# A change to a kernel

A Trainium2 kernel in Tile for eight cores. Each change is traced through the code before it is run; then its result is given, and at the end why.

## The inputs

From the reference program:

~~~python
D_MODEL = 1024
BATCH = 1
SEQ = 1024
DEPTH = 1
CHUNK = 64
N_META = 16
N_PAD = CHUNK - N_META
WINDOW = 128
WINDOW_CHUNKS = WINDOW // CHUNK
HEAD_DIM = 64
N_Q_HEADS = 8
N_KV_HEADS = 2
Q_PER_KV = N_Q_HEADS // N_KV_HEADS
ATTN_WIDTH = N_Q_HEADS * HEAD_DIM
KV_WIDTH = N_KV_HEADS * HEAD_DIM
POOL_WIDTH = D_MODEL // 2
POOL_WINDOWS = (2, 4, 8, 16)
N_POOL_GROUPS = len(POOL_WINDOWS)
POOL_GROUP = POOL_WIDTH // N_POOL_GROUPS
MAX_POOL = max(POOL_WINDOWS)
N_BRANCHES = 2
IN_WIDTH = ATTN_WIDTH + 2 * KV_WIDTH + POOL_WIDTH + N_BRANCHES * D_MODEL
REL_BUCKETS = 32
REL_MAX_DIST = 128
N_GROUPS = 4
EXPERTS_PER_GROUP = 4
N_EXPERTS = N_GROUPS * EXPERTS_PER_GROUP
TOP_K_INNER = 2
D_EXPERT = 256
EPS = 1e-6
NEG_INF = -1e30
kernel_name = "hybrid_swa_sink_pool_hmoe_block"
_drawn_inputs = setup_float32
def setup_float32(seed: int = 0) -> dict:
    key = jax.random.key(0)
    ks = jax.random.split(key, 21)
    nrm = lambda k, shape, s: jax.random.normal(k, shape, jnp.float32) * s
    return {
        "x": nrm(ks[0], (BATCH, SEQ, D_MODEL), 1.0),
        "meta_tokens": nrm(ks[1], (N_META, D_MODEL), 1.0),
        "rel_bias": nrm(ks[2], (REL_BUCKETS, N_Q_HEADS), 0.5),
        "attn_norm_g": 1.0 + nrm(ks[3], (DEPTH, D_MODEL), 0.05),
        "w_in": nrm(ks[4], (DEPTH, D_MODEL, IN_WIDTH), D_MODEL ** -0.5),
        "b_in": nrm(ks[5], (DEPTH, IN_WIDTH), 0.02),
        "sinks": nrm(ks[6], (DEPTH, N_Q_HEADS), 1.0),
        "pool_w": nrm(ks[7], (DEPTH, N_POOL_GROUPS, POOL_GROUP, POOL_GROUP), POOL_GROUP ** -0.5),
        "pool_scale": 1.0 + nrm(ks[8], (DEPTH, POOL_WIDTH), 0.1),
        "w_attn_out": nrm(ks[9], (DEPTH, ATTN_WIDTH, D_MODEL), ATTN_WIDTH ** -0.5),
        "w_pool_out": nrm(ks[10], (DEPTH, POOL_WIDTH, D_MODEL), POOL_WIDTH ** -0.5),
        "w_o": nrm(ks[11], (DEPTH, D_MODEL, D_MODEL), D_MODEL ** -0.5),
        "ffn_norm_g": 1.0 + nrm(ks[12], (DEPTH, D_MODEL), 0.05),
        "w_router_group": nrm(ks[13], (DEPTH, D_MODEL, N_GROUPS), D_MODEL ** -0.5),
        "b_router_group": nrm(ks[14], (DEPTH, N_GROUPS), 0.01),
        "w_router_expert": nrm(ks[15], (DEPTH, D_MODEL, N_EXPERTS), D_MODEL ** -0.5),
        "b_router_expert": nrm(ks[16], (DEPTH, N_GROUPS, EXPERTS_PER_GROUP), 0.01),
        "w_gate": nrm(ks[17], (DEPTH, N_EXPERTS, D_MODEL, D_EXPERT), D_MODEL ** -0.5),
        "w_up": nrm(ks[18], (DEPTH, N_EXPERTS, D_MODEL, D_EXPERT), D_MODEL ** -0.5),
        "w_down": nrm(ks[19], (DEPTH, N_EXPERTS, D_EXPERT, D_MODEL), D_EXPERT ** -0.5),
        "final_norm_g": 1.0 + nrm(ks[20], (D_MODEL,), 0.05),
    }
def setup_float32(seed=0):
    import zlib
    import numpy as np
    out = dict(_drawn_inputs(seed))
    spreads = {}
    factors = {'b_in': 2.845, 'sinks': 8.0, 'b_router_group': 5.399, 'b_router_expert': 6.189}
    for name, (base, spread) in spreads.items():
        noise = np.random.default_rng([zlib.crc32(name.encode()), seed]).standard_normal(out[name].shape)
        drawn = base * np.exp(spread * noise) if base else spread * noise
        out[name] = jnp.asarray(drawn.astype(out[name].dtype))
    for name, factor in factors.items():
        out[name] = (out[name] * factor).astype(out[name].dtype)
    return out
def setup_inputs():
    return {k: jnp.asarray(v).astype(jnp.bfloat16) for k, v in setup_float32(0).items()}
~~~

## The kernel

This version passes the check below.

~~~python
import numpy as np
import ml_dtypes
import concourse.bass as bass
from concourse import mybir
from concourse.libnrt import PhysicalAddress, get_dma_mask_from_physical, logical_to_physical_core_id
BF = mybir.dt.bfloat16
F32 = mybir.dt.float32
U32 = mybir.dt.uint32
ACT = mybir.ActivationFunctionType
ALU = mybir.AluOpType
AX = mybir.AxisListType
GROUPS = [list(range(8))]
CAP = 32
LIM = CAP
MORE = min(256 // (LIM + 1), 16)
NEG = -1.0e30
EPS = 1e-6
TINY = 2.0 ** -64
D = 1024
def input_shard_spec():
    return {}
def _bucket(rel):
    n = abs(rel)
    f = n if n < 8 else 7 + sum(n >= t for t in (8, 12, 16, 23, 32, 46, 64, 91))
    return f + (16 if rel > 0 else 0)
FW = 191 + 2 * 79
def _bias_onehots():
    tab = np.zeros((8, 32, FW), np.float32)
    for r in range(8):
        for m in range(191):
            tab[r, _bucket(m - 127), m] = 1.0
        for half in range(2):
            for m in range(79):
                tab[r, _bucket(m - 15 - 64 * (2 * r + 1 + half)), 191 + 79 * half + m] = 1.0
    return tab.astype(ml_dtypes.bfloat16)
def _consts():
    c = np.zeros((128, 457), np.float32)
    c[:, 440:456] = 4 + np.arange(16)[None, :] // 4
    c[:, 456] = 1.0
    c[:, 0:128] = np.eye(128)
    c[:, 128:256] = np.triu(np.ones((128, 128)), 1) - 64.0 * np.eye(128)
    c[:, 256:256 + CAP] = np.arange(CAP)[None, :] - 64.0
    c[:, 256 + LIM:256 + CAP] = 1000.0
    c[:, 288:304] = np.arange(16)[None, :]
    c[:, 304:312] = (np.arange(128)[:, None] // 16) == np.arange(8)[None, :]
    for p in range(128):
        c[p, 312 + (p // 64) * 64 + 63 - p % 64] = 1.0
    return c.astype(ml_dtypes.bfloat16)
def kernel(tc, ins, outs):
    nc = tc.nc
    out = outs[0]
    V, S, G, T = nc.vector, nc.scalar, nc.gpsimd, nc.tensor
    cst_d = nc.inline_tensor(_consts(), name="cst_tab")
    oh_d = nc.inline_tensor(_bias_onehots(), name="oh_tab")
    flag = np.zeros((8, 128, 2), np.float32)
    flag[0, :, 0] = 1.0
    flag[0, :, 1] = NEG
    flag_d = nc.inline_tensor(flag.astype(ml_dtypes.bfloat16), name="flag_tab")
    pid = nc.sync.partition_id()
    with tc.sbuf_pool(name="wp", bufs=1) as wp, tc.sbuf_pool(name="sb", bufs=1) as sb, \
            tc.tile_pool(name="dr", bufs=1, space=bass.MemoryType.DRAM) as dr, \
            tc.psum_pool(name="pp", bufs=8) as pp:
        p1_cm = tc.sbuf_pool(name="p1", bufs=1)
        p1 = p1_cm.__enter__()
        def ps(name):
            return pp.tile([128, 512], F32, name=name, tag="ps")
        def psb(name):
            return pp.tile([128, 1024], BF, name=name, tag="ps")
        def st(shape, dt, name, **kw):
            return sb.tile(shape, dt, name=name, **kw)
        def s1(shape, dt, name, **kw):
            return p1.tile(shape, dt, name=name, **kw)
        cst = st([128, 457], BF, "cst")
        ident = cst[:, 0:128]
        utri = cst[:, 128:256]
        iotac = cst[:, 256:288]
        iota16 = cst[:, 288:304]
        hmask = cst[:, 304:312]
        flip = cst[:, 312:440]
        igrp = cst[:, 440:456]
        onec = cst[:, 456:457]
        xa = st([128, D], BF, "xa")
        xb = st([80, D], BF, "xb", tag="xb")
        win_v = ins["w_in"][0].rearrange("(p k) n -> p k n", k=8)
        wqkv = wp.tile([128, 8, 768], BF, name="wqkv", tag="w_a")
        wpool = wp.tile([128, 8, 512], BF, name="wpool", tag="w_b")
        wg1 = p1.tile([128, 8, 1024], BF, name="wg1")
        wg2 = p1.tile([128, 8, 1024], BF, name="wg2")
        wao = p1.tile([128, 4, D], BF, name="wao")
        wpo = p1.tile([128, 4, D], BF, name="wpo")
        wo = wp.tile([128, 8, D], BF, name="wo")
        wde = wp.tile([128, 2, 2, D], BF, name="wde")
        oh = s1([32, FW], BF, "oh")
        relb = st([32, 8], BF, "relb")
        brow = s1([1, 3328], BF, "brow")
        rb = st([128, 20], BF, "rb")
        ag = st([128, 8], BF, "ag")
        fl = st([128, 2], BF, "fl")
        pw = s1([128, 4, 128], BF, "pw")
        x2 = ins["x"][0]
        prow = st([1, 2588], BF, "prow")
        wr = st([128, 8, 20], BF, "wr")
        wrg = s1([128, 8, 4], BF, "wrg")
        wre = s1([128, 8, 16], BF, "wre")
        xs = [st([128, 8, 4, CAP], BF, "xs%d" % q) for q in range(4)]
        xr = [st([128, 8, 4, CAP], BF, "xr%d" % q) for q in range(4)]
        yr = [[st([128, D], BF, "yr%d%d" % (j, t)) for t in range(2)] for j in range(2)]
        ys = [[st([128, D], BF, "ys%d%d" % (j, t)) for t in range(2)] for j in range(2)]
        every = [st([128, 7, 512], BF, "every%d" % n) for n in range(2)]
        S.dma_start(out=cst[:], in_=cst_d[:, :])
        S.dma_start(out=xb[0:16, :], in_=ins["meta_tokens"][:, :])
        S.dma_start(out=ag[:], in_=ins["attn_norm_g"][0].rearrange("(p k) -> p k", k=8))
        S.dma_start(out=brow[:], in_=ins["b_in"][:, :])
        S.dma_start(out=prow[:, 0:1024], in_=ins["ffn_norm_g"][:, :])
        nc.sync.dma_start(out=xa[:], in_=x2[bass.ds(pid * 128, 128), :])
        nc.sync.dma_start(out=xb[16:80, :], in_=x2[bass.ds(((pid + 7) % 8) * 128 + 64, 64), :])
        nc.sync.dma_start(out=wqkv[:, :, 512:768], in_=win_v[:, :, 512:768])
        nc.sync.dma_start(out=oh[:], in_=oh_d[bass.ds(pid, 1), :, :].rearrange("o b n -> (o b) n"))
        nc.sync.dma_start(out=relb[:], in_=ins["rel_bias"][:, :])
        nc.sync.dma_start(out=fl[:], in_=flag_d[bass.ds(pid, 1), :, :].rearrange("o b n -> (o b) n"))
        nc.sync.dma_start(out=wqkv[:, :, 0:512], in_=win_v[:, :, 0:512])
        E = mybir.EngineType
        order = tc.manual_schedule(engines={E.PE, E.Activation, E.DVE, E.Pool, E.SP})
        order.__enter__()
        zt = st([128, 512], BF, "zt")
        V.memset(zt[:], 0.0)
        ones = st([1, 208], BF, "ones")
        V.memset(ones[:], 1.0)
        mhalf = st([128, 1], F32, "mhalf")
        V.memset(mhalf[:], -0.5)
        for q in range(2):
            V.memset(every[q][:].rearrange("p r f -> p (r f)").bitcast(U32), 0)
        def warm(name, n):
            wu = ps(name)
            for i in range(n):
                T.matmul(wu[:], lhsT=zt[:, 0:128], rhs=zt[:], start=True, stop=True)
        warm("wu0", 9)
        cols = {}
        for nm, lo in (("vps", 640), ("kps", 512)):
            cols[nm] = ps(nm)
            T.matmul(cols[nm][:, 0:208], lhsT=brow[:, lo:lo + 128], rhs=ones[:], start=True, stop=False, skip_group_check=True)
        qps0 = ps("qps0")
        for i in range(2):
            T.matmul(qps0[:, 128 * i:128 * i + 128], lhsT=brow[:, 128 * i:128 * i + 128], rhs=ones[:, 0:128], start=True, stop=False,
                     skip_group_check=True)
        warm("wu00", 5)
        sq2 = st([128, D], BF, "sq2")
        hg = st([128, D], BF, "hg")
        sq, sqb = sq2, hg[0:80, :]
        uT = s1([128, 8, 208], BF, "uT")
        ssa = st([128, 1], F32, "ssa")
        ssb = st([80, 1], F32, "ssb")
        rna = st([128, 1], F32, "rna")
        rnb = st([80, 1], F32, "rnb")
        xna = s1([128, D], BF, "xna")
        xnb = s1([80, D], BF, "xnb")
        ag32 = st([128, 8], F32, "ag32")
        V.tensor_scalar(ag32[:], ag[:], 32.0, None, ALU.mult)
        S.activation(sq[:], xa[:], ACT.Square, accum_out=ssa[:])
        G.dma_start(out=prow[:, 1556:1564], in_=ins["sinks"][:, :])
        G.dma_start(out=prow[:, 1536:1540], in_=ins["b_router_group"][:, :])
        G.dma_start(out=prow[:, 1540:1556], in_=ins["b_router_expert"][:, :, :].rearrange("o g e -> o (g e)"))
        G.dma_start(out=prow[:, 1024:1536], in_=ins["pool_scale"][:, :])
        G.tensor_scalar(rna[:], ssa[:], EPS * D, None, ALU.add)
        G.tensor_tensor(rna[:], rna[:], mhalf[:], ALU.pow)
        V.tensor_scalar(xna[:], xa[:], rna[:], None, ALU.mult)
        S.activation(sqb, xb[:], ACT.Square, accum_out=ssb[:])
        G.tensor_scalar(rnb[:], ssb[:], EPS * D, None, ALU.add)
        G.tensor_tensor(rnb[:], rnb[:], mhalf[0:80, :], ALU.pow)
        G.dma_start(out=prow[:, 1564:2588], in_=ins["final_norm_g"][:].unsqueeze(0))
        flf = st([128, 2], F32, "flf")
        flm = st([128, 1], F32, "flm")
        G.tensor_copy(flf[:], fl[:])
        G.tensor_scalar(flm[:], fl[:, 0:1], -1.0, 1.0, ALU.mult, ALU.add)
        btab = s1([128, 8, 145], BF, "btab")
        fps = ps("fps")
        T.matmul(fps[0:8, 0:FW], lhsT=relb[:], rhs=oh[:], start=True, stop=True)
        fsb = s1([8, FW], BF, "fsb")
        S.copy(fsb[:], fps[0:8, 0:FW])
        fdr = dr.tile([8, FW], BF, name="fdr")
        nc.sync.dma_start(out=wpool[:], in_=win_v[:, :, 768:1280])
        nc.sync.dma_start(out=fdr[:], in_=fsb[:])
        nc.sync.dma_start(out=pw[:], in_=ins["pool_w"][0].rearrange("g c e -> c g e"))
        nc.sync.dma_start(out=wg1[:, :, 0:512], in_=win_v[:, :, 1280:1792])
        fa = fdr[:]
        for hf in range(2):
            rows = slice(64 * hf, 64 * hf + 64)
            nc.sync.dma_start(out=btab[rows, :, 0:16],
                              in_=bass.AP(fa.tensor, fa.offset + 191 + 79 * hf, [[1, 64], [FW, 8], [1, 16]]))
        nc.sync.dma_start(out=btab[0:64, :, 16:144], in_=bass.AP(fa.tensor, fa.offset, [[1, 64], [FW, 8], [1, 128]]))
        nc.sync.dma_start(out=wg1[:, :, 512:1024], in_=win_v[:, :, 1792:2304])
        nc.sync.dma_start(out=wao[:], in_=ins["w_attn_out"][0].rearrange("(t p) n -> p t n", p=128))
        nc.sync.dma_start(out=wg2[:, :, 0:512], in_=win_v[:, :, 2304:2816])
        nc.sync.dma_start(out=wpo[:], in_=ins["w_pool_out"][0].rearrange("(t p) n -> p t n", p=128))
        nc.sync.dma_start(out=wg2[:, :, 512:1024], in_=win_v[:, :, 2816:3328])
        wo_v = ins["w_o"][0].rearrange("(k p) n -> p k n", p=128)
        for k0, k1 in ((0, 4), (4, 6), (6, 8)):
            nc.sync.dma_start(out=wo[:, k0:k1], in_=wo_v[:, k0:k1])
        nc.sync.dma_start(out=wrg[:], in_=ins["w_router_group"][0].rearrange("(k p) n -> p k n", p=128))
        nc.sync.dma_start(out=wre[:], in_=ins["w_router_expert"][0].rearrange("(k p) n -> p k n", p=128))
        pt = {}
        def turn_x(nm, xn, n):
            pt[nm] = [psb("pt%s%d" % (nm, q)) for q in range(2)]
            xv = xn[:].rearrange("t (p k) -> t k p", k=8)
            for k in range(8):
                T.transpose(pt[nm][k // 4][:, k % 4 * n:(k % 4 + 1) * n], xv[:, k, :], ident[0:n, 0:n])
        def put_u(nm, n, lo, q):
            ks = slice(4 * q, 4 * q + 4)
            V.tensor_tensor(uT[:, ks, lo:lo + n], pt[nm][q][:, 0:4 * n].rearrange("p (k t) -> p k t", k=4),
                            ag32[:, ks].unsqueeze(2).to_broadcast([128, 4, n]), ALU.mult)
        fg = sb.tile([128, D], BF, name="fg")
        bpf = []
        def spread_fg(q):
            bpf.append(ps("bpf"))
            T.matmul(bpf[q][:], lhsT=ones[:, 0:128], rhs=prow[:, 512 * q:512 * q + 512], start=True, stop=True)
        turn_x("a", xna, 128)
        spread_fg(0)
        warm("wu1", 1)
        V.tensor_scalar(xnb[:], xb[:], rnb[:], None, ALU.mult)
        put_u("a", 128, 80, 0)
        for k in range(4, 8):
            S.mul(uT[:, k, 80:208], pt["a"][1][:, (k - 4) * 128:(k - 3) * 128], ag32[:, k:k + 1])
        turn_x("b", xnb, 80)
        spread_fg(1)
        warm("wu2", 2)
        put_u("b", 80, 0, 0)
        put_u("b", 80, 0, 1)
        for q in range(2):
            S.mul(fg[:, 512 * q:512 * q + 512], bpf[q][:], 32.0)
        hd = s1([128, 8, 16], BF, "hd")
        hd2 = s1([128, 8, 16], BF, "hd2")
        uTp = s1([128, 8, 16], BF, "uTp")
        G.tensor_scalar(hd[:], uT[:, :, 0:16], flf[:, 0:1], None, ALU.mult)
        G.tensor_scalar(hd2[:], uT[:, :, 64:80], flm[:], None, ALU.mult)
        G.tensor_tensor(uTp[:], hd[:], hd2[:], ALU.add)
        def spread(dst, src, n, mul):
            bp = ps("bp")
            T.matmul(bp[:, 0:n], lhsT=ones[:, 0:128], rhs=src, start=True, stop=True)
            S.mul(dst, bp[:, 0:n], mul)
        def column(name, lo):
            o = cols[name]
            for k in range(8):
                T.matmul(o[:, 0:208], lhsT=wqkv[:, k, lo:lo + 128], rhs=uT[:, k, :], start=False, stop=(k == 7), skip_group_check=True)
            return o
        vps = column("vps", 640)
        kps = column("kps", 512)
        vT = s1([128, 208], BF, "vT")
        vTm = s1([128, 8, 16], BF, "vTm")
        S.copy(vT[:], vps[:, 0:208])
        G.tensor_copy(vTm[:], vT[:, 0:16].unsqueeze(1).to_broadcast([128, 8, 16]))
        kT = s1([128, 208], BF, "kT")
        kTs = s1([128, 208], BF, "kTs")
        V.tensor_copy(kT[:], kps[:, 0:208])
        S.copy(kTs[0:64, :], kps[64:128, 0:208])
        S.copy(kTs[64:128, :], kps[0:64, 0:208])
        qT = s1([128, 4, 128], BF, "qT")
        for i in range(4):
            if i % 2 == 0:
                qps = ps("qps2") if i else qps0
            o = qps[:, i % 2 * 128:i % 2 * 128 + 128]
            for k in range(8):
                T.matmul(o, lhsT=wqkv[:, k, 128 * i:128 * i + 128], rhs=uT[:, k, 80:208], start=(i >= 2 and k == 0), stop=(i < 2 and k == 7),
                         skip_group_check=True)
            if i >= 2:
                T.matmul(o, lhsT=brow[:, 128 * i:128 * i + 128], rhs=ones[:, 0:128], start=False, stop=True, skip_group_check=True)
            if i % 2:
                S.mul(qT[:, i - 1:i + 1], qps[:, 0:256].rearrange("p (i t) -> p i t", i=2), 0.125)
        sps = ps("sps")
        T.matmul(sps[:, 0:28], lhsT=ones[:, 0:128], rhs=prow[:, 1536:1564], start=True, stop=True)
        for g in range(4):
            T.matmul(sps[:, 32 + g:33 + g], lhsT=prow[:, 1024 + 128 * g:1152 + 128 * g], rhs=ones[:, 0:1],
                     start=True, stop=True, skip_group_check=True)
        pscol = st([128, 4], F32, "pscol")
        V.tensor_copy(rb[:, 0:4], sps[:, 0:4])
        V.tensor_scalar(rb[:, 4:20], sps[:, 4:20], TINY, None, ALU.mult)
        V.tensor_scalar(pscol[:], sps[:, 32:36], 0.5, None, ALU.mult)
        V.tensor_copy(btab[:, :, 144:145], sps[:, 20:28].unsqueeze(2))
        vwp = psb("vwp")
        for c in range(2):
            T.transpose(vwp[:, 128 * c:128 * c + 128], vT[:, 16 + 64 * c:144 + 64 * c], ident)
        T.transpose(vwp[:, 256:384], vTm[:].rearrange("p a b -> p (a b)"), ident)
        vw = s1([128, 2, 128], BF, "vw")
        V.tensor_copy(vw[:], vwp[:, 0:256].rearrange("p (c n) -> p c n", c=2))
        vmb = s1([128, 8, 64], BF, "vmb")
        for g in range(2):
            V.tensor_tensor(vmb[:, 4 * g:4 * g + 4, :],
                            vwp[:, 256 + 64 * g:320 + 64 * g].unsqueeze(1).to_broadcast([128, 4, 64]),
                            hmask[:, 4 * g:4 * g + 4].unsqueeze(2).to_broadcast([128, 4, 64]), ALU.mult)
        dT = s1([128, 4, 128], BF, "dT")
        pooled = []
        def pool_in(g):
            pps = ps("pps%d" % g)
            for k in range(8):
                T.matmul(pps[:, 16:144], lhsT=wpool[:, k, 128 * g:128 * g + 128], rhs=uT[:, k, 80:208], start=(k == 0), stop=(k == 7),
                         skip_group_check=True)
            for k in range(8):
                T.matmul(pps[:, 0:16], lhsT=wpool[:, k, 128 * g:128 * g + 128], rhs=uTp[:, k, :], start=(k == 0), stop=(k == 7),
                         skip_group_check=True)
            p0 = s1([128, 144], F32, "pool%d_0" % g)
            (S.copy if g % 2 else V.tensor_copy)(p0[:], pps[:, 0:144])
            cur, sh = p0, 1
            while sh < 2 << g:
                nx = s1([128, 144], F32, "pool%d_%d" % (g, sh))
                lo = 2 * sh - 1
                G.tensor_tensor(nx[:, lo:144], cur[:, lo:144], cur[:, lo - sh:144 - sh], ALU.add)
                cur, sh = nx, sh * 2
            pooled.append((cur, p0))
        for g in range(4):
            pool_in(g)
        th = {}
        def gate(br, n):
            wg = (wg1, wg2)[br]
            gp = ps("gp%d%d" % (br, n))
            for k in range(8):
                T.matmul(gp[:], lhsT=uT[:, k, 80:208], rhs=wg[:, k, 512 * n:512 * n + 512], start=(k == 0), stop=False)
            lo = 1280 + 1024 * br + 512 * n
            T.matmul(gp[:], lhsT=ones[:, 0:128], rhs=brow[:, lo:lo + 512], start=False, stop=True)
            t_ = s1([128, 512], F32, "th%d%d" % (br, n), tag="th", bufs=3)
            S.activation(t_[:], gp[:], ACT.Tanh, scale=0.5)
            th[br, n] = t_
        S.copy(btab[64:128, :, 16:80], btab[0:64, :, 16:80])
        V.tensor_copy(btab[64:128, :, 80:144], btab[0:64, :, 80:144])
        V.tensor_scalar(btab[0:64, :, 16:80], btab[0:64, :, 16:80], flf[0:64, 1:2], None, ALU.add)
        gate(0, 0)
        pe = s1([128, 8, 145], BF, "pe")
        nmx = st([128, 8], F32, "nmx")
        ssum = st([128, 8], F32, "ssum")
        rs = st([128, 8], F32, "rs")
        pn = s1([128, 8, 128], BF, "pn")
        pm = s1([128, 8, 16], BF, "pm")
        rsv = rs[:].rearrange("p (g s) -> p g s", g=2)
        ssv = ssum[:].rearrange("p (g s) -> p g s", g=2)
        def normalise(g):
            gs = slice(4 * g, 4 * g + 4)
            V.reciprocal(rsv[:, g], ssv[:, g])
            V.tensor_tensor(pn[:, gs], pe[:, gs, 16:144], rs[:, gs].unsqueeze(2).to_broadcast([128, 4, 128]), ALU.mult)
            V.tensor_tensor(pm[:, gs], pe[:, gs, 0:16], rs[:, gs].unsqueeze(2).to_broadcast([128, 4, 16]), ALU.mult)
        for b in range(4):
            g, s = b // 2, b % 2
            h0 = 4 * g + s
            kk = kT if s == g else kTs
            rw = slice(64 * s, 64 * s + 64)
            sp = ps("sp%d" % b)
            T.matmul(sp[:, 0:290], lhsT=flip, rhs=btab[:, h0:h0 + 3:2, :], start=True, stop=False, skip_group_check=True)
            for hh in range(2):
                for c in range(2):
                    lq = qT[rw, 2 * g + hh, 64 * c:64 * c + 64]
                    rows = slice(64 * c, 64 * c + 64)
                    b0 = hh * 145
                    last = hh == 1 and c == 1
                    T.matmul(sp[rows, b0:b0 + 16], lhsT=lq, rhs=kk[rw, 0:16], start=False, stop=False, skip_group_check=True)
                    T.matmul(sp[rows, b0 + 16:b0 + 144], lhsT=lq, rhs=kk[rw, 16 + 64 * c:144 + 64 * c],
                             start=False, stop=last, skip_group_check=True)
            V.tensor_reduce(nmx[:, h0:h0 + 3:2], sp[:, 0:290].rearrange("p (h c) -> p h c", h=2), AX.X, ALU.max, negate=True)
            for hh in range(2):
                h = h0 + 2 * hh
                S.activation(pe[:, h, :], sp[:, hh * 145:(hh + 1) * 145], ACT.Exp, bias=nmx[:, h:h + 1], accum_out=ssum[:, h:h + 1])
        normalise(0)
        for g in range(2):
            cur, p0 = pooled[g]
            V.scalar_tensor_tensor(dT[:, g, :], cur[:, 16:144], 1.0 / (2 << g), p0[:, 16:144], ALU.mult, ALU.subtract)
        normalise(1)
        for g in range(2, 4):
            cur, p0 = pooled[g]
            V.scalar_tensor_tensor(dT[:, g, :], cur[:, 16:144], 1.0 / (2 << g), p0[:, 16:144], ALU.mult, ALU.subtract)
        gate(0, 1)
        ptb_ps = [psb("ptb0"), psb("ptb1")]
        ptm_ps = psb("ptm")
        ptm = s1([128, 128], BF, "ptm_s")
        ptb = s1([128, 8, 128], BF, "ptb_s")
        for h in range(8):
            T.transpose(ptb_ps[h // 4][:, h % 4 * 128:h % 4 * 128 + 128], pn[:, h, :], ident)
        T.transpose(ptm_ps[:, 0:128], pm[:].rearrange("p h j -> p (h j)"), ident)
        S.copy(ptb[:, 0:4], ptb_ps[0][:, 0:512].rearrange("p (h q) -> p h q", h=4))
        V.tensor_copy(ptb[:, 4:8], ptb_ps[1][:, 0:512].rearrange("p (h q) -> p h q", h=4))
        V.tensor_copy(ptm[:], ptm_ps[:, 0:128])
        yps = ps("yps")
        for g in range(4):
            T.matmul(yps[:, 128 * g:128 * g + 128], lhsT=pw[:, g, :], rhs=dT[:, g, :], start=True, stop=True)
        yT = s1([128, 4, 128], BF, "yT")
        V.tensor_tensor(yT[:], yps[:].rearrange("p (g t) -> p g t", g=4), pscol[:].unsqueeze(2).to_broadcast([128, 4, 128]), ALU.mult)
        aps = ps("aps")
        for h in range(8):
            t, s, g = h // 2, h % 2, h // 4
            for c in range(2):
                o = aps[64 * s:64 * s + 64, t * 128 + 64 * c:t * 128 + 64 * c + 64]
                T.matmul(o, lhsT=vw[:, c, 64 * g:64 * g + 64], rhs=ptb[:, h, 64 * c:64 * c + 64], start=True, stop=False, skip_group_check=True)
                T.matmul(o, lhsT=vmb[:, h, :], rhs=ptm[:, 64 * c:64 * c + 64], start=False, stop=True, skip_group_check=True)
        aT = s1([128, 4, 128], BF, "aT")
        S.mul(aT[:], aps[:].rearrange("p (t q) -> p t q", t=4), 0.5)
        mx = {}
        def proj(br, n):
            wz, act_in = ((wao, aT), (wpo, yT))[br]
            zp = ps("zp%d%d" % (br, n))
            for t in range(4):
                T.matmul(zp[:], lhsT=act_in[:, t, :], rhs=wz[:, t, 512 * n:512 * n + 512], start=(t == 0), stop=(t == 3))
            m_ = th[br, n]
            V.scalar_tensor_tensor(m_[:], m_[:], 1.0, zp[:], ALU.add, ALU.mult)
            mx[br, n] = m_
        mT = s1([128, 8, 128], BF, "mT")
        mb = s1([128, D], BF, "mb")
        def mix(n):
            sl = slice(512 * n, 512 * n + 512)
            V.tensor_tensor(mb[:, sl], mx[0, n][:], mx[1, n][:], ALU.add)
        def turn(n):
            m = psb("mtp%d" % n)
            for k in range(4):
                T.transpose(m[:, 128 * k:128 * k + 128], mb[:, 512 * n + 128 * k:512 * n + 128 * k + 128], ident)
            (V.tensor_copy if n else S.copy)(mT[:, 4 * n:4 * n + 4, :], m[:, 0:512].rearrange("p (k t) -> p k t", k=4))
        hps = [ps("hp0"), ps("hp1")]
        def resid(n, k0, k1):
            hp = hps[n]
            sl = slice(512 * n, 512 * n + 512)
            for k in range(k0, k1):
                T.matmul(hp[:], lhsT=mT[:, k, :], rhs=wo[:, k, sl], start=(k == 0), stop=(k == 7), skip_group_check=True)
        gate(1, 0)
        proj(0, 0)
        proj(0, 1)
        proj(1, 0)
        mix(0)
        gate(1, 1)
        turn(0)
        proj(1, 1)
        mix(1)
        resid(0, 0, 4)
        resid(1, 0, 4)
        turn(1)
        for n in range(2):
            T.matmul(hps[n][:], lhsT=ident, rhs=xa[:, 512 * n:512 * n + 512], start=False, stop=False, skip_group_check=True)
        wge = wp.tile([128, 2, 8, 256], BF, name="wge", tag="w_b")
        wue = wp.tile([128, 2, 8, 256], BF, name="wue", tag="w_a")
        for j in range(2):
            ex = bass.ds(pid * 2 + j, 1)
            nc.sync.dma_start(out=wge[:, j], in_=ins["w_gate"][0, ex].rearrange("o (k p) f -> p (o k) f", p=128))
            nc.sync.dma_start(out=wue[:, j], in_=ins["w_up"][0, ex].rearrange("o (k p) f -> p (o k) f", p=128))
            nc.sync.dma_start(out=wde[:, j], in_=ins["w_down"][0, ex].rearrange("o (t p) n -> p (o t) n", p=128))
        order.__exit__(None, None, None)
        order = tc.manual_schedule(engines={E.PE, E.Activation, E.DVE})
        order.__enter__()
        ss2 = st([128, 2], F32, "ss2")
        resid(0, 4, 6)
        resid(1, 4, 6)
        resid(0, 6, 8)
        resid(1, 6, 8)
        p1_cm.__exit__(None, None, None)
        p2_cm = tc.sbuf_pool(name="p2", bufs=1, reuse_waits="tile")
        p2 = p2_cm.__enter__()
        def st(shape, dt, name, **kw):
            return p2.tile(shape, dt, name=name, **kw)
        u2p = [psb("u2p0"), psb("u2p1")]
        u2T = st([128, 8, 128], BF, "u2T")
        def norm_in(n):
            sl = slice(512 * n, 512 * n + 512)
            V.tensor_tensor(hg[:, sl], hps[n][:], fg[:, sl], ALU.mult)
            for k in range(4):
                T.transpose(u2p[n][:, k * 128:(k + 1) * 128], hg[:, 512 * n + k * 128:512 * n + (k + 1) * 128], ident)
        def square(n):
            sl = slice(512 * n, 512 * n + 512)
            S.activation(sq2[:, sl], hps[n][:], ACT.Square, accum_out=ss2[:, n:n + 1])
        def u2turn(n, copy):
            copy(u2T[:, 4 * n:4 * n + 4], u2p[n][:, 0:512].rearrange("p (k t) -> p k t", k=4))
        norm_in(0)
        square(0)
        norm_in(1)
        square(1)
        u2turn(0, V.tensor_copy)
        G.tensor_copy(wr[:, :, 0:4], wrg[:])
        G.tensor_scalar(wr[:, :, 4:20], wre[:], TINY, None, ALU.mult)
        def rstd2(ss, name):
            r = st([128, 1], F32, name)
            V.scalar_tensor_tensor(r[:], ss[:, 0:1], EPS * D, ss[:, 1:2], ALU.add, ALU.add)
            G.tensor_tensor(r[:], r[:], mhalf[:], ALU.pow)
            return r
        r2 = rstd2(ss2, "r2")
        u2turn(1, V.tensor_copy)
        lp = ps("lp")
        for k in range(8):
            T.matmul(lp[:, 0:20], lhsT=u2T[:, k, :], rhs=wr[:, k, :], start=(k == 0), stop=(k == 7))
        warm("wu3", 8)
        lg = st([128, 24], F32, "lg")
        V.memset(lg[:, 0:4], -3.0e38)
        V.scalar_tensor_tensor(lg[:, 4:24], lp[:, 0:20], r2[:], rb[:], ALU.mult, ALU.add)
        u2 = st([128, D], BF, "u2")
        S.mul(u2[:], hg[:], r2[:])
        g8 = st([128, 8], F32, "g8")
        gi = st([128, 8], U32, "gi")
        V.max(out=g8[:], in_=lg[:, 0:8])
        V.max_index(out=gi[:], in_max=g8[:], in_values=lg[:, 0:8])
        le = st([128, 16], F32, "le")
        V.scalar_tensor_tensor(le[:], igrp, gi[:, 0:1], lg[:, 8:24], ALU.not_equal, ALU.subtract, reverse1=True)
        e8 = st([128, 8], F32, "e8")
        ei = st([128, 8], U32, "ei")
        V.max(out=e8[:], in_=le[:])
        V.max_index(out=ei[:], in_max=e8[:], in_values=le[:])
        m1 = st([128, 16], BF, "m1")
        m2 = st([128, 16], BF, "m2")
        V.tensor_scalar(m1[:], iota16, ei[:, 0:1], None, ALU.is_equal)
        V.tensor_scalar(m2[:], iota16, ei[:, 1:2], None, ALU.is_equal)
        pos = ps("pos")
        T.matmul(pos[:, 0:16], lhsT=utri, rhs=m1[:], start=True, stop=False)
        T.matmul(pos[:, 0:16], lhsT=utri, rhs=m2[:], start=False, stop=True)
        T.matmul(pos[0:1, 32:48], lhsT=onec, rhs=m1[:], start=True, stop=False, skip_group_check=True)
        T.matmul(pos[0:1, 32:48], lhsT=onec, rhs=m2[:], start=False, stop=True, skip_group_check=True)
        dm = st([128, 2, 8, CAP], BF, "dm")
        posv = pos[:, 0:16].rearrange("p (s j) -> p j s", j=2)
        warm("wu4", 2)
        ngm = st([128, 1], F32, "ngm")
        G.tensor_scalar(ngm[:], g8[:, 0:1], -1.0, None, ALU.mult)
        dd = st([128, 1], F32, "dd")
        G.tensor_tensor(dd[:], e8[:, 1:2], e8[:, 0:1], ALU.subtract)
        for j in range(2):
            V.tensor_tensor(dm[:, j], iotac.unsqueeze(1).to_broadcast([128, 8, CAP]),
                            posv[:, j].unsqueeze(2).to_broadcast([128, 8, CAP]), ALU.is_equal)
        most = st([1, 1], U32, "most")
        V.tensor_reduce(most[:], pos[0:1, 32:48], AX.X, ALU.max)
        for j in range(2):
            for kk in range(4):
                dp = ps("dp%d%d" % (j, kk))
                for q in range(2):
                    k = 2 * kk + q
                    T.matmul(dp[:, 256 * q:256 * q + 256], lhsT=u2[:, 128 * k:128 * k + 128], rhs=dm[:, j], start=True, stop=True)
                b = 2 * j + kk // 2
                dst = xs[b][:, :, kk % 2 * 2:kk % 2 * 2 + 2, :].rearrange("p s q c -> p q s c")
                src = dp[:].rearrange("p (q s c) -> p q s c", q=2, s=8)
                if kk % 2:
                    S.copy(dst, src)
                    with tc.collective(replica_groups=GROUPS, shared_outs=[xr[b][:]], sems=1, stream="d%d" % b) as cc:
                        inc = cc.remote_dma_broadcast_einops(
                            xr[b][:].rearrange("p r k c -> p r (k c)"), xs[b][:].rearrange("p s k c -> p s (k c)"),
                            remote_sem=cc.sems[0], rearrange="R p S f -> S p R f")
                        cc.wait_inc(cc.sems[0], inc, acquire=[xr[b][:]])
                else:
                    V.tensor_copy(dst, src)
        gex = st([128, 4], F32, "gex")
        gsum = st([128, 1], F32, "gsum")
        S.activation(gex[:], lg[:, 4:8], ACT.Exp, bias=ngm[:], accum_out=gsum[:])
        ed = st([128, 1], F32, "ed")
        S.activation(ed[:], dd[:], ACT.Exp, scale=1.0 / TINY)
        den = st([128, 1], F32, "den")
        V.scalar_tensor_tensor(den[:], ed[:], 1.0, gsum[:], ALU.add, ALU.mult)
        w1 = st([128, 1], F32, "w1")
        V.reciprocal(w1[:], den[:])
        V.tensor_scalar(w1[:], w1[:], 0.5, None, ALU.mult)
        w2 = st([128, 1], F32, "w2")
        V.tensor_tensor(w2[:], w1[:], ed[:], ALU.mult)
        gt = st([128, 16], F32, "gt")
        V.tensor_scalar(gt[:], m1[:], w1[:], None, ALU.mult)
        V.scalar_tensor_tensor(gt[:], m2[:], w2[:], gt[:], ALU.mult, ALU.add)
        dgo = st([128, 2, 2, 8, 16], BF, "dgo")
        gtv = gt[:].rearrange("p (s j) -> p j s", j=2)
        for j in range(2):
            V.tensor_tensor(dgo[:, j].rearrange("p t s c -> p s t c"), dm[:, j].rearrange("p s (t c) -> p s t c", t=2),
                            gtv[:, j].unsqueeze(2).unsqueeze(3).to_broadcast([128, 8, 2, 16]), ALU.mult)
        ng = sb.tile([128, D], BF, name="ng", tag="xb")
        for q in range(2):
            spread(ng[:, 512 * q:512 * q + 512], prow[:, 1564 + 512 * q:2076 + 512 * q], 512, 32.0)
        hT = [st([128, 2, 2, 8, 16], BF, "hT%d" % j) for j in range(2)]
        yps = {}
        def mm_in(o, j, f, q, ks):
            w = (wge, wue)[q]
            for k in ks:
                T.matmul(o, lhsT=w[:, j, k, 128 * f:128 * f + 128], rhs=xr[2 * j + k // 4][:, :, k % 4, :],
                         start=(k == 0), stop=(k == 7))
        def silu(j, f, gp, up, ts):
            tt = st([128, 8, 2, 16], F32, "tt%d%d" % (j, f))
            aa = st([128, 8, 2, 16], F32, "aa%d%d" % (j, f))
            gv = gp.rearrange("p (r t c) -> p r t c", r=8, t=2)
            uv = up.rearrange("p (r t c) -> p r t c", r=8, t=2)
            S.activation(tt[:], gv, ACT.Tanh, scale=0.5)
            hv = hT[j][:, f].rearrange("p t r c -> p r t c")
            for t in ts:
                V.scalar_tensor_tensor(aa[:, :, t], tt[:, :, t], 1.0, gv[:, :, t], ALU.add, ALU.mult)
            for t in ts:
                V.tensor_tensor(hv[:, :, t], aa[:, :, t], uv[:, :, t], ALU.mult)
        def expert_in(j, f, ts=(slice(0, 2),)):
            gu = ps("gu%d%d" % (j, f))
            for q in range(2):
                mm_in(gu[:, 256 * q:256 * q + 256], j, f, q, range(8))
            silu(j, f, gu[:, 0:256], gu[:, 256:512], ts)
        def expert_in_halves(j):
            gu = {(f, q): ps("gu%d%d%d" % (j, f, q)) for f in range(2) for q in range(2)}
            for f in range(2):
                for q in range(2):
                    mm_in(gu[f, q][:, 0:256], j, f, q, range(4))
            for f in range(2):
                for q in range(2):
                    mm_in(gu[f, q][:, 0:256], j, f, q, range(4, 8))
                silu(j, f, gu[f, 0][:, 0:256], gu[f, 1][:, 0:256], (slice(0, 2),))
        def expert_out(j, f):
            for t in range(2):
                for n in range(2):
                    if f == 0:
                        yps[j, t, n] = ps("yp%d%d%d" % (j, t, n))
                    T.matmul(yps[j, t, n][:], lhsT=hT[j][:, f, t].rearrange("p r c -> p (r c)"),
                             rhs=wde[:, j, f, 512 * n:512 * n + 512], start=(f == 0), stop=(f == 1))
        def give_back(j):
            for t in range(2):
                V.tensor_copy(ys[j][t][:, 0:512], yps[j, t, 0][:])
                S.copy(ys[j][t][:, 512:1024], yps[j, t, 1][:])
                with tc.collective(replica_groups=GROUPS, shared_outs=[yr[j][t][:]], sems=1, stream="c%d%d" % (j, t)) as cc:
                    inc = cc.remote_dma_broadcast_einops(yr[j][t][:], ys[j][t][:], remote_sem=cc.sems[0],
                                                         rearrange="R (S c) f -> S (R c) f")
                    cc.wait_inc(cc.sems[0], inc, acquire=[yr[j][t][:]])
        def combine(j, t, n):
            T.matmul(hps[n][:], lhsT=dgT[:, 2 * j + t, :], rhs=yr[j][t][:, 512 * n:512 * n + 512],
                     start=False, stop=(j == 1 and t == 1), skip_group_check=True)
        expert_in_halves(0)
        expert_out(0, 0)
        expert_in(1, 0)
        expert_out(0, 1)
        give_back(0)
        expert_in(1, 1, (slice(0, 1), slice(1, 2)))
        expert_out(1, 0)
        dgp = psb("dgp")
        for q in range(4):
            T.transpose(dgp[:, q * 128:(q + 1) * 128], dgo[:, q // 2, q % 2].rearrange("p s c -> p (s c)"), ident)
        dgT = st([128, 4, 128], BF, "dgT")
        S.copy(dgT[:], dgp[:, 0:512].rearrange("p (q t) -> p q t", q=4))
        expert_out(1, 1)
        give_back(1)
        for t in range(2):
            for n in range(2):
                combine(0, t, n)
        full = nc.values_load(most[0:1, 0:1], engines=(E.PE, E.Activation, E.DVE, E.SP), min_val=0, max_val=128)
        with tc.If(full > LIM):
            x2t = st([128, 8, 128], BF, "x2t")
            for n in range(2):
                xp = psb("xp%d" % n)
                for k in range(4):
                    T.transpose(xp[:, 128 * k:128 * k + 128], u2[:, 512 * n + 128 * k:512 * n + 128 * k + 128], ident)
                V.tensor_copy(x2t[:, 4 * n:4 * n + 4], xp[:, 0:512].rearrange("p (k t) -> p k t", k=4))
            pos2 = ps("pos2")
            T.matmul(pos2[:, 0:16], lhsT=utri, rhs=m1[:], start=True, stop=False)
            T.matmul(pos2[:, 0:16], lhsT=utri, rhs=m2[:], start=False, stop=True)
            T.matmul(pos2[0:1, 32:48], lhsT=onec, rhs=m1[:], start=True, stop=False, skip_group_check=True)
            T.matmul(pos2[0:1, 32:48], lhsT=onec, rhs=m2[:], start=False, stop=True, skip_group_check=True)
            gov = st([128, 16], F32, "gov")
            V.scalar_tensor_tensor(gov[:], pos2[:, 0:16], LIM - 64.0, gt[:], ALU.is_ge, ALU.mult)
            cu = st([1, 16], F32, "cu")
            c8 = st([1, 8], F32, "c8")
            ci = st([1, 8], U32, "ci")
            V.scalar_tensor_tensor(cu[:], iota16[0:1], 1.0 / 32, pos2[0:1, 32:48], ALU.mult, ALU.add)
            V.max(out=c8[:], in_=cu[:])
            V.max_index(out=ci[:], in_max=c8[:], in_values=cu[:])
            for e0 in range(0, MORE, 8):
                if e0:
                    V.match_replace(out=cu[:], in_to_replace=c8[:], in_values=cu[:], imm_value=-1.0)
                    V.max(out=c8[:], in_=cu[:])
                    V.max_index(out=ci[:], in_max=c8[:], in_values=cu[:])
                cib = st([1, 8], BF, "cib%d" % e0)
                V.tensor_copy(cib[:], ci[:])
                T.matmul(pos2[:, 64:72], lhsT=ones[:, 0:128], rhs=cib[:], start=True, stop=True, skip_group_check=True)
                cis = st([128, 8], F32, "cis%d" % e0)
                V.tensor_copy(cis[:], pos2[:, 64:72])
                for i in range(min(8, MORE - e0)):
                    sel = nc.values_load(ci[0:1, i:i + 1], engines=(E.SP,), min_val=0, max_val=15)
                    wgo = st([128, 8, 512], BF, "wgo", tag="wgo")
                    wdo = st([128, 2, D], BF, "wdo", tag="wdo")
                    for q, w in enumerate(("w_gate", "w_up")):
                        nc.sync.dma_start(out=wgo[:, :, 256 * q:256 * q + 256],
                                          in_=ins[w][0, bass.ds(sel, 1)].rearrange("o (k p) f -> p (o k) f", p=128))
                    nc.sync.dma_start(out=wdo[:], in_=ins["w_down"][0, bass.ds(sel, 1)].rearrange("o (t p) n -> p (o t) n", p=128))
                    go = ps("go")
                    for k in range(8):
                        T.matmul(go[:], lhsT=x2t[:, k], rhs=wgo[:, k], start=(k == 0), stop=(k == 7))
                    gsel = st([128, 16], F32, "gsel", tag="gsel")
                    gcol = st([128, 1], F32, "gcol", tag="gcol")
                    V.scalar_tensor_tensor(gsel[:], iota16, cis[:, i:i + 1], gov[:], ALU.is_equal, ALU.mult, accum_out=gcol[:])
                    tto = st([128, 256], F32, "tto", tag="tto")
                    hto = st([128, 256], BF, "hto", tag="hto")
                    S.activation(tto[:], go[:, 0:256], ACT.Tanh, scale=0.5)
                    V.scalar_tensor_tensor(tto[:], tto[:], 1.0, go[:, 0:256], ALU.add, ALU.mult)
                    V.scalar_tensor_tensor(hto[:], tto[:], gcol[:], go[:, 256:512], ALU.mult, ALU.mult)
                    hp = psb("hp")
                    for f in range(2):
                        T.transpose(hp[:, 128 * f:128 * f + 128], hto[:, 128 * f:128 * f + 128], ident)
                    htt = st([128, 2, 128], BF, "htt", tag="htt")
                    V.tensor_copy(htt[:], hp[:, 0:256].rearrange("p (f t) -> p f t", f=2))
                    for n in range(2):
                        for f in range(2):
                            T.matmul(hps[n][:], lhsT=htt[:, f], rhs=wdo[:, f, 512 * n:512 * n + 512], start=False, stop=False,
                                     skip_group_check=True)
        hn = st([128, 512], BF, "hn")
        ss3 = st([128, 2], F32, "ss3")
        for t in range(2):
            for n in range(2):
                combine(1, t, n)
        bs = st([128, 6], F32, "bs")
        bm = st([128, 2], F32, "bm")
        V.bn_stats(bs[:], hps[0][:])
        S.activation(sq2[:, 512:1024], hps[1][:], ACT.Square, accum_out=ss3[:, 0:1])
        V.scalar_tensor_tensor(bm[:], bs[:, 1:5:3], 256.0, bs[:, 1:5:3], ALU.mult, ALU.mult)
        V.scalar_tensor_tensor(bm[:], bm[:], 1.0, bs[:, 2:6:3], ALU.mult, ALU.add, accum_out=ss3[:, 1:2])
        r3 = rstd2(ss3, "r3")
        V.tensor_tensor(hn[:], hps[0][:], ng[:, 0:512], ALU.mult)
        fo = [st([128, 512], BF, "fo%d" % n) for n in range(2)]
        V.tensor_scalar(fo[0][:], hn[:], r3[:], None, ALU.mult)
        V.scalar_tensor_tensor(fo[1][:], hps[1][:], r3[:], ng[:, 512:1024], ALU.mult, ALU.mult)
        piece = [(q // 2, slice(64 * (q % 2), 64 * (q % 2) + 64)) for q in range(4)]
        with tc.collective(replica_groups=GROUPS, shared_outs=[e[:] for e in every], sems=4, stream="o") as cc:
            for arm in tc.SwitchCoreId([mybir.EngineType.Pool]):
                me = arm.logical % 8
                root = logical_to_physical_core_id(arm.logical - me, arm.node_id_4, trn_type="TRN2")
                if me:
                    pa = PhysicalAddress.from_phys(root)
                    for q, (n, rows) in enumerate(piece):
                        cc.remote_dma(every[n][rows, me - 1, :], fo[n][rows, :], remote_sem=cc.sems[q], pid=pa.pnc, routing_id=pa.rid,
                                      dma_engine_mask=get_dma_mask_from_physical(int(arm) % 128, root))
                else:
                    total = 0
                    for r in range(1, 8):
                        src = logical_to_physical_core_id(arm.logical + r, arm.node_id_4, trn_type="TRN2")
                        total += bin(get_dma_mask_from_physical(src, root)).count("1")
                    cc.wait_entry_barrier(synchronizes=[e[:] for e in every])
                    for q, (n, rows) in enumerate(piece):
                        cc.wait_inc(cc.sems[q], total, acquire=[every[n][rows]])
        order.__exit__(None, None, None)
        ov = out[0].rearrange("(r p) f -> p r f", p=128)
        for n in range(2):
            nc.sync.dma_start(out=ov[:, 0, 512 * n:512 * n + 512], in_=fo[n][:])
        for n, rows in piece:
            nc.sync.dma_start(out=ov[rows, 1:8, 512 * n:512 * n + 512], in_=every[n][rows])
        p2_cm.__exit__(None, None, None)
~~~

## The check

Each version is built for the chip and then run in the instruction-level simulator with its race detector on. The run must end, and the outputs must be finite and agree with the reference within bounds. A version can fail by a data race, a semaphore race, a deadlock, NaN or inf, wrong values, a read of memory that it has not written, or a refusal by the build. The simulator fills memory that was never written with NaN and refuses most reads of bytes that still belong to an earlier tile. Tile gives a tile its slot at its first write; tiles of one tag take their slots in the order in which the code first writes them, while other ready work may be reordered; a deadlock over slots is found when the kernel is built. The race detector takes semaphore waits and drains, with what follows from them, as order. Queue order serves between TensorE's matmuls and transposes, except in the row-tile case below; on another engine it does not order a compute instruction's write after an earlier compute instruction's read, whatever the distance. It also counts as data races, when nothing orders them, two engines on one PSUM bank and 32-partition quadrant, reads included; two matmuls from different row tiles of one tiling mode into one bank and quadrant; and two Pool instructions in which different Q7 cores both read or both write the same 16 partitions, the cores being counted from each operand's start partition. A wait on an engine's compute instruction covers its earlier compute instructions. Most reads of SBUF or PSUM bytes last written under another tensor's name are refused, padding included.

## Change 1, to the kernel above

~~~diff
--- before.py
+++ after.py
@@ -110,8 +110,6 @@
         S.dma_start(out=cst[:], in_=cst_d[:, :])
         S.dma_start(out=xb[0:16, :], in_=ins["meta_tokens"][:, :])
         S.dma_start(out=ag[:], in_=ins["attn_norm_g"][0].rearrange("(p k) -> p k", k=8))
-        S.dma_start(out=brow[:], in_=ins["b_in"][:, :])
-        S.dma_start(out=prow[:, 0:1024], in_=ins["ffn_norm_g"][:, :])
         nc.sync.dma_start(out=xa[:], in_=x2[bass.ds(pid * 128, 128), :])
         nc.sync.dma_start(out=xb[16:80, :], in_=x2[bass.ds(((pid + 7) % 8) * 128 + 64, 64), :])
         nc.sync.dma_start(out=wqkv[:, :, 512:768], in_=win_v[:, :, 512:768])
@@ -134,6 +132,8 @@
             wu = ps(name)
             for i in range(n):
                 T.matmul(wu[:], lhsT=zt[:, 0:128], rhs=zt[:], start=True, stop=True)
+        G.dma_start(out=brow[:], in_=ins["b_in"][:, :])
+        G.dma_start(out=prow[:, 0:1024], in_=ins["ffn_norm_g"][:, :])
         warm("wu0", 9)
         cols = {}
         for nm, lo in (("vps", 640), ("kps", 512)):
@@ -157,16 +157,16 @@
         ag32 = st([128, 8], F32, "ag32")
         V.tensor_scalar(ag32[:], ag[:], 32.0, None, ALU.mult)
         S.activation(sq[:], xa[:], ACT.Square, accum_out=ssa[:])
-        G.dma_start(out=prow[:, 1556:1564], in_=ins["sinks"][:, :])
-        G.dma_start(out=prow[:, 1536:1540], in_=ins["b_router_group"][:, :])
-        G.dma_start(out=prow[:, 1540:1556], in_=ins["b_router_expert"][:, :, :].rearrange("o g e -> o (g e)"))
-        G.dma_start(out=prow[:, 1024:1536], in_=ins["pool_scale"][:, :])
         G.tensor_scalar(rna[:], ssa[:], EPS * D, None, ALU.add)
         G.tensor_tensor(rna[:], rna[:], mhalf[:], ALU.pow)
         V.tensor_scalar(xna[:], xa[:], rna[:], None, ALU.mult)
         S.activation(sqb, xb[:], ACT.Square, accum_out=ssb[:])
         G.tensor_scalar(rnb[:], ssb[:], EPS * D, None, ALU.add)
         G.tensor_tensor(rnb[:], rnb[:], mhalf[0:80, :], ALU.pow)
+        G.dma_start(out=prow[:, 1556:1564], in_=ins["sinks"][:, :])
+        G.dma_start(out=prow[:, 1536:1540], in_=ins["b_router_group"][:, :])
+        G.dma_start(out=prow[:, 1540:1556], in_=ins["b_router_expert"][:, :, :].rearrange("o g e -> o (g e)"))
+        G.dma_start(out=prow[:, 1024:1536], in_=ins["pool_scale"][:, :])
         G.dma_start(out=prow[:, 1564:2588], in_=ins["final_norm_g"][:].unsqueeze(0))
         flf = st([128, 2], F32, "flf")
         flm = st([128, 1], F32, "flm")
~~~

### Trace

1. Hunks in order.
 - Hunk 1 removes two DMAs from the ScalarE queue: `brow` (p1 pool, [1, 3328] bf16, 6656 bytes) and `prow[:, 0:1024]`.
 - Hunk 2 adds the same two transfers on `G`, after the memsets and before `warm("wu0", 9)`, inside the manual schedule that holds `E.Pool`.
 - Hunk 3 moves four `G` DMAs into `prow` (columns 1556:1564, 1536:1540, 1540:1556, 1024:1536) from before `G.tensor_scalar(rna...)` to after the `rnb` pow. No shape, tag, PSUM bank or pool changes.

2. Legality on the new queue. The source of `brow` is `b_in`, [1, 3328] bf16, into a [1, 3328] bf16 tile; `ffn_norm_g` is [1, 1024] bf16 into bf16 columns. There is no cast, transpose or PSUM operand. The Trainium skill's DMA page lets GpSimd issue plain DMAs by software descriptor generation, with 16 as the full completion count. `final_norm_g` already goes into the same tile this way. Both operands are legal.

3. Does any reader of `brow` come before its write in the code? The first is `T.matmul(cols[nm][:, 0:208], lhsT=brow[:, lo:lo + 128], ...)` at lo=640, then lo=512, then `qps0` with i=0 and 1. All follow `warm("wu0", 9)`, and the DMA line stands above that warm. The last readers are `gate(1, 1)`, columns 2816:3328. So the written range 0:3328 covers every read, and each matmul gets a tracked wait on the DMA.

4. Readers of `prow`. `spread_fg(0)` takes 0:512 and `spread_fg(1)` takes 512:1024, both after `turn_x`, so after hunk 2's write. `sps` reads 1536:1564 and 1024+128g up to 1536 at g=3; these come after `column`, far below hunk 3's new place. Columns 1536:1540, 1540:1556 and 1556:1564 together fill 28 columns, the width of `sps[:, 0:28]`. `spread` for `ng` reads 1564:2588. The pieces 0:1024, 1024:1536, 1536:1564 and 1564:2588 leave no hole and do not overlap, so the new order among the DMAs cannot change any byte.

5. Can the pinned Pool order close a cycle? Pool now runs: `brow` DMA, `prow` DMA, `rna` add, `rna` pow, `rnb` add, `rnb` pow, four DMAs, `final_norm_g`, `flf`, `flm`. The `rna` add needs `ssa`, from the ScalarE Square of `xa`, which needs an SP load. `rnb` needs `ssb`, from `xb`, loaded by ScalarE and SP. `sqb` lives in `hg`, which nothing earlier touches.
 Neither Square needs a matmul, so Pool reaches its four moved DMAs without PE. PE in turn waits on `brow`, whose DMA is first on Pool and depends on nothing. The following PE waits, through `xna` and `uT`, lead to Pool's pow and back to ScalarE and SP loads. No edge from Pool's DMAs or its pow returns to PE, so the suspicion of a deadlock closes.

6. Does PSUM slot order shift? `wu0`, `vps`, `kps`, `qps0`, `wu00` are first written in the same sequence; the eight `ps` slots see the same tiles. The delay of PE at `vps` adds time only.

7. SBUF slots: `brow` and `prow` each get their slot at a first write that is now later, after `zt`, `ones` and `every`. Both have their own default tag with `bufs=1`; totals are unchanged. After `p1` closes, p2 tiles may reuse `brow`'s bytes; its last access is the `gate(1, 1)` matmul, above `p1_cm.__exit__`, as before, and `reuse_waits="tile"` orders the reuse. The fresh writer on `G` completes before those reads, so it adds no hanging write.

8. Do neighbours on Pool lose an order they need? The pair `G.tensor_scalar(rna...)`, `G.tensor_tensor(rna...)` was adjacent already and starts at partition 0 in every operand, so each Q7 core keeps its own 16 partitions. `ssa` reaches Pool by a tracked cross-engine wait, not through the DMAs that used to stand before it. `rnb` over 80 partitions uses cores 0 to 4 in the same way. The moved DMAs read only DRAM inputs and write partition 0 of `prow`, which no Pool instruction reads.

9. Semaphores: two more software DMAs join five at the start, seven in all before the collectives. The Trainium skill's DMA page warns that two DMAs in flight on one semaphore can blur a count. Tile has eight DMA-SW processors and emits the waits itself, so seven need not share; the collective semaphores are separate.

10. Forecast: the riskiest new access is the `vps` matmul reading `brow`, now filled by a Pool DMA. `G.dma_start(out=brow[:], ...)` stands above it and gives the tracked dependency. Nothing followed here reaches a failure; the change moves issue time and queue only, so a pass is expected.

Verdict before the run: it passes the check (chance of passing: 92 in 100).

### Result

The version passed the check.

## Why change 1 passed

A near version read memory that it had not written, or went out of bounds:

~~~text
concourse.bass_interp.WorkerFailure: Worker process crashed during simulation: 2 (exit code 1), 3 (exit code 1), 4 (exit code 1), 5 (exit code 1), 6 (exit code 1), 7 (exit code 1), 8 (exit code 1)
Worker 2 raised RuntimeError: Attempt to read data for sbuf tensor brow_123 (id: 19) accessed memory that's uninitialized
(The other workers' errors are in this exception's `raised`, and on stderr.)
~~~

From that version to this one:

~~~diff
--- before.py
+++ after.py
@@ -133,4 +133,6 @@
             for i in range(n):
                 T.matmul(wu[:], lhsT=zt[:, 0:128], rhs=zt[:], start=True, stop=True)
+        G.dma_start(out=brow[:], in_=ins["b_in"][:, :])
+        G.dma_start(out=prow[:, 0:1024], in_=ins["ffn_norm_g"][:, :])
         warm("wu0", 9)
         cols = {}
@@ -156,6 +158,4 @@
         V.tensor_scalar(ag32[:], ag[:], 32.0, None, ALU.mult)
         S.activation(sq[:], xa[:], ACT.Square, accum_out=ssa[:])
-        G.dma_start(out=brow[:], in_=ins["b_in"][:, :])
-        G.dma_start(out=prow[:, 0:1024], in_=ins["ffn_norm_g"][:, :])
         G.tensor_scalar(rna[:], ssa[:], EPS * D, None, ALU.add)
         G.tensor_tensor(rna[:], rna[:], mhalf[:], ALU.pow)
~~~

The change could break most easily at the first readers of `brow`: the matmuls `T.matmul(cols[nm][:, 0:208], lhsT=brow[:, lo:lo + 128], ...)` and the two into `qps0`, which PE issues between `warm("wu0", 9)` and `warm("wu00", 5)`. What keeps them right is that `G.dma_start(out=brow[:], in_=ins["b_in"][:, :])` stands above `warm("wu0", 9)`. Tile tracks dependencies in the order in which the code is written, so the matmuls wait for a write that is already recorded.

The near version had the same DMA on the same queue, but below `S.activation(sq[:], xa[:], ACT.Square, accum_out=ssa[:])`, after those matmuls. No earlier write existed to wait for, and worker 2 stopped with "Attempt to read data for sbuf tensor brow_123 (id: 19) accessed memory that's uninitialized". The two versions differ only in where the `brow` and `prow[:, 0:1024]` DMAs stand.

The `prow` pieces are safe in either place: `spread_fg(0)`, the `sps` matmuls and the `ng` spread all come later in the code than every `prow` DMA. Pool's new order closes no cycle, since `ssa` and `ssb` need loads and ScalarE but no PE result.

On a chip. No chip run of this version is shown, and a pass in the simulator leaves that open.

The trace in hindsight. The forecast was right. Step 3 decided it: it set the DMA line against the first `brow` matmuls, exactly where the near version failed. Step 7 is true but incomplete: "after `zt`, `ones` and `every`" omits `mhalf`, also first written before the DMA; the unchanged totals stand. Step 9 is loose: "Two more software DMAs join five at the start, seven in all" recounts correctly (four moved, `final_norm_g`, two new), but "need not share" a semaphore is a guess about Tile's assignment, not printed; the pass settles it for the checker only. Step 5's freedom from a cycle and step 4's column cover (0:1024, 1024:1536, 1536:1564, 1564:2588) recount correctly.

To carry over. When a load moves to another queue or another place in a Tile kernel, find the first reader of each destination in code order and check that the load is written above it; early matmuls that preload a bias are easy to overlook.
